# Per-token square sums for the RMS norms: tile reduction moved from VectorE/GpSimd onto the TensorE ones-matmul

A Trainium2 kernel in raw Bass, reviewed for correctness before it was run.

## The reference

~~~python
import jax, jax.numpy as jnp
from jax import lax
import numpy as np
import math
D_MODEL = 1024
BATCH = 1
SEQ = 256
DEPTH = 4
CHUNK = 64
QBLOCK = 128
ROPE_THETA = 10000.0
EPS = 1e-6
N_MIXERS = 3
N_A = (DEPTH + 2) // 3
N_B = (DEPTH + 1) // 3
N_C = DEPTH // 3
A_WIDTH = D_MODEL
CONV_WIDTH = 3
B_HEADS = 16
B_HEAD_DIM = 64
B_WIDTH = B_HEADS * B_HEAD_DIM
IDX_HEADS = 8
IDX_DIM = 64
IDX_ROPE_DIM = 32
TOPK_MAX = 256
B_IN_COLS = 4 * B_WIDTH + IDX_HEADS * IDX_DIM + IDX_DIM + IDX_HEADS
C_HEADS = 16
C_Q_LORA = 384
C_KV_LORA = 256
C_NOPE = 64
C_ROPE = 32
C_V = 64
C_QK = C_NOPE + C_ROPE
C_WIDTH = C_HEADS * C_V
C_IN_COLS = C_Q_LORA + C_KV_LORA + C_ROPE + C_WIDTH
def rmsnorm(x, g):
    xf = x.astype(jnp.float32)
    y = xf * lax.rsqrt(jnp.mean(xf * xf, axis=-1, keepdims=True) + EPS)
    return (y * g.astype(jnp.float32)).astype(x.dtype)
def rope(x, pos):
    d = x.shape[-1]
    half = d // 2
    inv = ROPE_THETA ** (-jnp.arange(half, dtype=jnp.float32) / half)
    ang = pos.astype(jnp.float32)[..., None] * inv
    cos = jnp.cos(ang)[:, :, None, :]
    sin = jnp.sin(ang)[:, :, None, :]
    xf = x.astype(jnp.float32)
    x1, x2 = xf[..., :half], xf[..., half:]
    out = jnp.concatenate([x1 * cos - x2 * sin, x2 * cos + x1 * sin], axis=-1)
    return out.astype(x.dtype)
def chunk_visible(q_pos, k_pos):
    return (k_pos // CHUNK)[None, :] <= (q_pos // CHUNK)[:, None]
def short_conv_mixer(xn, w_in, conv_w, conv_b, w_out):
    bg, cg, hv, z = jnp.split(xn @ w_in, 4, axis=-1)
    u = cg * hv
    y = lax.conv_general_dilated(
        u, conv_w[:, None, :].astype(u.dtype), window_strides=(1,),
        padding=[(CONV_WIDTH - 1, 0)], dimension_numbers=("NWC", "WIO", "NWC"),
        feature_group_count=A_WIDTH) + conv_b
    return (bg * y * jax.nn.silu(z)) @ w_out
def dsa_mixer(xn, positions, w_in, q_norm, k_norm, w_out):
    bsz, seq, _ = xn.shape
    cuts = np.cumsum([B_WIDTH, B_WIDTH, B_WIDTH, B_WIDTH, IDX_HEADS * IDX_DIM, IDX_DIM]).tolist()
    q, k, v, z, qi, ki, wi = jnp.split(xn @ w_in, cuts, axis=-1)
    q = rope(rmsnorm(q.reshape(bsz, seq, B_HEADS, B_HEAD_DIM), q_norm), positions)
    k = rope(rmsnorm(k.reshape(bsz, seq, B_HEADS, B_HEAD_DIM), k_norm), positions)
    v = v.reshape(bsz, seq, B_HEADS, B_HEAD_DIM)
    qi = qi.reshape(bsz, seq, IDX_HEADS, IDX_DIM)
    qi = jnp.concatenate([rope(qi[..., :IDX_ROPE_DIM], positions), qi[..., IDX_ROPE_DIM:]], axis=-1)
    ki = ki[:, :, None, :]
    ki = jnp.concatenate([rope(ki[..., :IDX_ROPE_DIM], positions), ki[..., IDX_ROPE_DIM:]], axis=-1)[:, :, 0, :]
    wi = wi * (IDX_HEADS ** -0.5 * IDX_DIM ** -0.5)
    topk = min(TOPK_MAX, seq // 4)
    nb = seq // QBLOCK
    scale = B_HEAD_DIM ** -0.5
    def blocks(t):
        return t.reshape((bsz * nb, QBLOCK) + t.shape[2:])
    bidx = jnp.repeat(jnp.arange(bsz, dtype=jnp.int32), nb)
    qstart = jnp.tile(jnp.arange(nb, dtype=jnp.int32) * QBLOCK, bsz)
    k_pos = jnp.arange(seq, dtype=jnp.int32)
    def attend(args):
        q_b, qi_b, w_b, b, q0 = args
        k_b, v_b, ki_b = k[b], v[b], ki[b]
        rel = jax.nn.relu(jnp.einsum("qhd,sd->qhs", qi_b, ki_b).astype(jnp.float32))
        score = jnp.einsum("qh,qhs->qs", w_b.astype(jnp.float32), rel)
        q_pos = q0 + jnp.arange(QBLOCK, dtype=jnp.int32)
        score = jnp.where(chunk_visible(q_pos, k_pos), score, -jnp.inf)
        top_val, top_idx = lax.top_k(score, topk)
        valid = jnp.isfinite(top_val)
        k_sel = k_b[top_idx]
        v_sel = v_b[top_idx]
        logits = jnp.einsum("qhd,qkhd->qhk", q_b, k_sel).astype(jnp.float32) * scale
        logits = jnp.where(valid[:, None, :], logits, -jnp.inf)
        p = jax.nn.softmax(logits, axis=-1).astype(v_sel.dtype)
        return jnp.einsum("qhk,qkhd->qhd", p, v_sel)
    o = lax.map(attend, (blocks(q), blocks(qi), blocks(wi), bidx, qstart))
    o = o.reshape(bsz, seq, B_WIDTH)
    return (o * jax.nn.silu(z)) @ w_out
def dense_chunk_attention(q, k, v, scale):
    bsz, seq, heads, dqk = q.shape
    nb = seq // QBLOCK
    qb = q.reshape(bsz, nb, QBLOCK, heads, dqk).transpose(1, 0, 2, 3, 4)
    starts = jnp.arange(nb, dtype=jnp.int32) * QBLOCK
    k_pos = jnp.arange(seq, dtype=jnp.int32)
    def attend(args):
        q_b, q0 = args
        logits = jnp.einsum("bqhd,bshd->bhqs", q_b, k).astype(jnp.float32) * scale
        mask = chunk_visible(q0 + jnp.arange(QBLOCK, dtype=jnp.int32), k_pos)
        logits = jnp.where(mask[None, None], logits, -jnp.inf)
        p = jax.nn.softmax(logits, axis=-1).astype(v.dtype)
        return jnp.einsum("bhqs,bshd->bqhd", p, v)
    o = lax.map(attend, (qb, starts))
    return o.transpose(1, 0, 2, 3, 4).reshape(bsz, seq, heads, v.shape[-1])
def mla_mixer(xn, positions, w_in, q_lat_norm, kv_lat_norm, w_uq, w_ukv, q_norm, k_norm, w_out):
    bsz, seq, _ = xn.shape
    cuts = np.cumsum([C_Q_LORA, C_KV_LORA, C_ROPE]).tolist()
    cq, ckv, kr, z = jnp.split(xn @ w_in, cuts, axis=-1)
    q = (rmsnorm(cq, q_lat_norm) @ w_uq).reshape(bsz, seq, C_HEADS, C_QK)
    kv = (rmsnorm(ckv, kv_lat_norm) @ w_ukv).reshape(bsz, seq, C_HEADS, C_NOPE + C_V)
    k_nope, v = kv[..., :C_NOPE], kv[..., C_NOPE:]
    k = jnp.concatenate([k_nope, jnp.broadcast_to(kr[:, :, None, :], (bsz, seq, C_HEADS, C_ROPE))], axis=-1)
    q = rmsnorm(q, q_norm)
    k = rmsnorm(k, k_norm)
    q = jnp.concatenate([q[..., :C_NOPE], rope(q[..., C_NOPE:], positions)], axis=-1)
    k = jnp.concatenate([k[..., :C_NOPE], rope(k[..., C_NOPE:], positions)], axis=-1)
    o = dense_chunk_attention(q, k, v, C_QK ** -0.5).reshape(bsz, seq, C_WIDTH)
    return (o * jax.nn.silu(z)) @ w_out
def first_inputs(seed: int = 0) -> dict:
    key = jax.random.key(seed)
    ks = iter(jax.random.split(key, 32))
    f32 = jnp.float32
    def dense(shape, fan_in):
        return jax.random.normal(next(ks), shape, f32) * fan_in ** -0.5
    def gain(shape):
        return 1.0 + 0.02 * jax.random.normal(next(ks), shape, f32)
    x = jax.random.normal(next(ks), (BATCH, SEQ, D_MODEL), f32)
    offset = jax.random.randint(next(ks), (BATCH,), 0, 64, dtype=jnp.int32) * CHUNK
    positions = offset[:, None] + jnp.arange(SEQ, dtype=jnp.int32)[None, :]
    return {
        "x": x,
        "positions": positions,
        "a_norm": gain((N_A, D_MODEL)),
        "a_w_in": dense((N_A, D_MODEL, 4 * A_WIDTH), D_MODEL),
        "a_conv_w": dense((N_A, CONV_WIDTH, A_WIDTH), CONV_WIDTH),
        "a_conv_b": 0.02 * jax.random.normal(next(ks), (N_A, A_WIDTH), f32),
        "a_w_out": dense((N_A, A_WIDTH, D_MODEL), A_WIDTH),
        "b_norm": gain((N_B, D_MODEL)),
        "b_w_in": dense((N_B, D_MODEL, B_IN_COLS), D_MODEL),
        "b_q_norm": gain((N_B, B_HEAD_DIM)),
        "b_k_norm": gain((N_B, B_HEAD_DIM)),
        "b_w_out": dense((N_B, B_WIDTH, D_MODEL), B_WIDTH),
        "c_norm": gain((N_C, D_MODEL)),
        "c_w_in": dense((N_C, D_MODEL, C_IN_COLS), D_MODEL),
        "c_q_lat_norm": gain((N_C, C_Q_LORA)),
        "c_kv_lat_norm": gain((N_C, C_KV_LORA)),
        "c_w_uq": dense((N_C, C_Q_LORA, C_HEADS * C_QK), C_Q_LORA),
        "c_w_ukv": dense((N_C, C_KV_LORA, C_HEADS * (C_NOPE + C_V)), C_KV_LORA),
        "c_q_norm": gain((N_C, C_QK)),
        "c_k_norm": gain((N_C, C_QK)),
        "c_w_out": dense((N_C, C_WIDTH, D_MODEL), C_WIDTH),
    }
def first_block(x, positions, a_norm, a_w_in, a_conv_w, a_conv_b, a_w_out,
              b_norm, b_w_in, b_q_norm, b_k_norm, b_w_out,
              c_norm, c_w_in, c_q_lat_norm, c_kv_lat_norm, c_w_uq, c_w_ukv, c_q_norm, c_k_norm, c_w_out):
    for i in range(DEPTH):
        kind, j = i % N_MIXERS, i // N_MIXERS
        if kind == 0:
            y = short_conv_mixer(rmsnorm(x, a_norm[j]), a_w_in[j], a_conv_w[j], a_conv_b[j], a_w_out[j])
        elif kind == 1:
            y = dsa_mixer(rmsnorm(x, b_norm[j]), positions, b_w_in[j], b_q_norm[j], b_k_norm[j], b_w_out[j])
        else:
            y = mla_mixer(rmsnorm(x, c_norm[j]), positions, c_w_in[j], c_q_lat_norm[j], c_kv_lat_norm[j],
                          c_w_uq[j], c_w_ukv[j], c_q_norm[j], c_k_norm[j], c_w_out[j])
        x = x + y
    return x
DEPTH_2 = 2
N_MIXERS_2 = 2
EXPAND = 2
D_INNER = EXPAND * D_MODEL
POOL_WINDOWS = (2, 4, 8, 16)
N_POOL_GROUPS = len(POOL_WINDOWS)
POOL_GROUP_DIM = D_INNER // N_POOL_GROUPS
SB_HEADS = 16
SB_QK_DIM = 64
SB_V_DIM = D_INNER // SB_HEADS
SB_QK_WIDTH = SB_HEADS * SB_QK_DIM
Q_BLOCK = 128
RMS_EPS = 1e-6
N_POOL_LAYERS = (DEPTH_2 + 1) // 2
N_SB_LAYERS = DEPTH_2 // 2
def rms_norm(x, g):
    x32 = x.astype(jnp.float32)
    inv = lax.rsqrt(jnp.mean(x32 * x32, axis=-1, keepdims=True) + RMS_EPS)
    return (x32 * inv * g.astype(jnp.float32)).astype(x.dtype)
def causal_pool_minus_self(u, window):
    S = u.shape[1]
    u32 = u.astype(jnp.float32)
    c = jnp.cumsum(u32, axis=1)
    c_shift = jnp.pad(c, ((0, 0), (window, 0), (0, 0)))[:, :S]
    count = jnp.minimum(jnp.arange(S) + 1, window).astype(jnp.float32)
    mean = (c - c_shift) / count[None, :, None]
    return (mean - u32).astype(u.dtype)
def pooling_mixer(u, w_in, w_group, scale, w_out):
    B, S, _ = u.shape
    proj = u @ w_in
    xb, z = jnp.split(proj, 2, axis=-1)
    xg = xb.reshape(B, S, N_POOL_GROUPS, POOL_GROUP_DIM)
    pooled = jnp.stack(
        [causal_pool_minus_self(xg[:, :, gi], w) for gi, w in enumerate(POOL_WINDOWS)],
        axis=2)
    mixed = jnp.einsum('bsgi,gio->bsgo', pooled, w_group).reshape(B, S, D_INNER)
    y = mixed * scale * jax.nn.silu(z)
    return y @ w_out
def stick_breaking_attention(q, k, v):
    S = q.shape[2]
    scale = 1.0 / math.sqrt(q.shape[-1])
    n_blocks = S // Q_BLOCK
    outs = []
    for bi in range(n_blocks):
        q_lo = bi * Q_BLOCK
        k_len = q_lo + Q_BLOCK
        qb = q[:, :, q_lo:q_lo + Q_BLOCK].astype(jnp.float32)
        kb = k[:, :, :k_len].astype(jnp.float32)
        vb = v[:, :, :k_len].astype(jnp.float32)
        z = jnp.einsum('bhqd,bhkd->bhqk', qb, kb) * scale
        q_pos = q_lo + jnp.arange(Q_BLOCK)
        k_pos = jnp.arange(k_len)
        mask = k_pos[None, :] < q_pos[:, None]
        log_beta = jax.nn.log_sigmoid(z)
        log_om = jnp.where(mask, jax.nn.log_sigmoid(-z), 0.0)
        later = lax.cumsum(log_om, axis=3, reverse=True) - log_om
        a = jnp.where(mask, jnp.exp(log_beta + later), 0.0)
        outs.append(jnp.einsum('bhqk,bhkd->bhqd', a, vb))
    return jnp.concatenate(outs, axis=2).astype(v.dtype)
def stick_breaking_mixer(u, w_in, w_out):
    B, S, _ = u.shape
    proj = u @ w_in
    q, k, v, z = jnp.split(
        proj, [SB_QK_WIDTH, 2 * SB_QK_WIDTH, 2 * SB_QK_WIDTH + D_INNER], axis=-1)
    q = q.reshape(B, S, SB_HEADS, SB_QK_DIM).transpose(0, 2, 1, 3)
    k = k.reshape(B, S, SB_HEADS, SB_QK_DIM).transpose(0, 2, 1, 3)
    v = v.reshape(B, S, SB_HEADS, SB_V_DIM).transpose(0, 2, 1, 3)
    o = stick_breaking_attention(q, k, v)
    o = o.transpose(0, 2, 1, 3).reshape(B, S, D_INNER)
    y = o * jax.nn.silu(z)
    return y @ w_out
def second_inputs(seed: int = 0) -> dict:
    key = jax.random.key(seed)
    ks = jax.random.split(key, 10)
    f32 = jnp.float32
    x = jax.random.normal(ks[0], (BATCH, SEQ, D_MODEL), f32)
    norm_g = 1.0 + 0.02 * jax.random.normal(ks[1], (DEPTH_2, D_MODEL), f32)
    pool_w_in = jax.random.normal(ks[2], (N_POOL_LAYERS, D_MODEL, 2 * D_INNER), f32) * D_MODEL ** -0.5
    pool_w = jax.random.normal(ks[3], (N_POOL_LAYERS, N_POOL_GROUPS, POOL_GROUP_DIM, POOL_GROUP_DIM), f32) * POOL_GROUP_DIM ** -0.5
    pool_scale = 1.0 + 0.02 * jax.random.normal(ks[4], (N_POOL_LAYERS, D_INNER), f32)
    pool_w_out = jax.random.normal(ks[5], (N_POOL_LAYERS, D_INNER, D_MODEL), f32) * D_INNER ** -0.5
    sb_w_in = jax.random.normal(ks[6], (N_SB_LAYERS, D_MODEL, 2 * SB_QK_WIDTH + 2 * D_INNER), f32) * D_MODEL ** -0.5
    sb_w_out = jax.random.normal(ks[7], (N_SB_LAYERS, D_INNER, D_MODEL), f32) * D_INNER ** -0.5
    norm_f = 1.0 + 0.02 * jax.random.normal(ks[8], (D_MODEL,), f32)
    return {"x": x, "norm_g": norm_g, "pool_w_in": pool_w_in, "pool_w": pool_w,
            "pool_scale": pool_scale, "pool_w_out": pool_w_out, "sb_w_in": sb_w_in,
            "sb_w_out": sb_w_out, "norm_f": norm_f}
def second_block(x, norm_g, pool_w_in, pool_w, pool_scale, pool_w_out, sb_w_in, sb_w_out, norm_f):
    h = x
    for i in range(DEPTH_2):
        u = rms_norm(h, norm_g[i])
        j = i // N_MIXERS_2
        if i % N_MIXERS_2 == 0:
            h = h + pooling_mixer(u, pool_w_in[j], pool_w[j], pool_scale[j], pool_w_out[j])
        else:
            h = h + stick_breaking_mixer(u, sb_w_in[j], sb_w_out[j])
    return rms_norm(h, norm_f)
def setup_inputs(seed=0):
    out = dict(first_inputs(seed))
    for name, value in second_inputs(seed + 1).items():
        if name != "x":
            out[name + "_2"] = value
    return out
def reference(
    x, positions, a_norm, a_w_in, a_conv_w, a_conv_b, a_w_out, b_norm, b_w_in, b_q_norm,
    b_k_norm, b_w_out, c_norm, c_w_in, c_q_lat_norm, c_kv_lat_norm, c_w_uq, c_w_ukv, c_q_norm,
    c_k_norm, c_w_out, norm_g_2, pool_w_in_2, pool_w_2, pool_scale_2, pool_w_out_2, sb_w_in_2,
    sb_w_out_2, norm_f_2,
):
    x = first_block(
        x, positions, a_norm, a_w_in, a_conv_w, a_conv_b, a_w_out, b_norm, b_w_in, b_q_norm,
        b_k_norm, b_w_out, c_norm, c_w_in, c_q_lat_norm, c_kv_lat_norm, c_w_uq, c_w_ukv,
        c_q_norm, c_k_norm, c_w_out,
    )
    return second_block(
        x, norm_g_2, pool_w_in_2, pool_w_2, pool_scale_2, pool_w_out_2, sb_w_in_2, sb_w_out_2,
        norm_f_2,
    )
_drawn_inputs = setup_inputs
def setup_inputs(seed=0):
    import zlib
    import numpy as np
    out = dict(_drawn_inputs(seed))
    spreads = {}
    factors = {'b_norm': 2.781,
     'b_q_norm': 8.0,
     'b_k_norm': 8.0,
     'c_norm': 8.0,
     'c_q_lat_norm': 8.0,
     'c_kv_lat_norm': 8.0,
     'c_q_norm': 8.0,
     'c_k_norm': 8.0,
     'norm_g_2': 4.042,
     'pool_scale_2': 7.192,
     'norm_f_2': 2.712}
    for name, (base, spread) in spreads.items():
        noise = np.random.default_rng([zlib.crc32(name.encode()), seed]).standard_normal(out[name].shape)
        drawn = base * np.exp(spread * noise) if base else spread * noise
        out[name] = __import__('jax').numpy.asarray(drawn.astype(out[name].dtype))
    for name, factor in factors.items():
        out[name] = (out[name] * factor).astype(out[name].dtype)
    return out
~~~

## The kernel before

This version passed the check below.

Parts that the change does not touch are left out, as marked.

~~~python
from contextlib import ExitStack
import numpy as np
import concourse.bass as bass
from concourse import mybir
F32 = mybir.dt.float32
F32R = mybir.dt.float32r
I32 = mybir.dt.int32
ACT = mybir.ActivationFunctionType
ALU = mybir.AluOpType
ds = bass.ds
P = 128
D = 1024
T = 256
NK = D // P
NT = T // P
SLOT = 4096
EPS = 1e-6
NEG = -1.0e30
HIDDEN = -1.0e38
TAKEN = -3.0e38
TOPK = 64
HEADS = 16
W384 = 384
MAGIC = 12582912.0
TWO_PI = (6.28125, 0.0019350051879882812, float(np.float32(2 * np.pi - 6.28125 - 0.0019350051879882812)))
PI_SAFE = 3.1415925
A0, B0, C0, A1, P0, S0, END = 0, 10, 22, 36, 46, 62, 78
G_A, G_CW, G_CB, G_B, G_C, G_N2, G_NF = 0, 16, 64, 80, 88, 96, 112
G_QL, G_KVL, G_BQ, G_BK, G_CQ, G_CK, G_PS = 120, 123, 125, 126, 127, 128, 129
G_COLS = 145
C_ID, C_ONE, C_TRI, C_RB, C_RI, C_SEL1, C_SEL2, C_INV = 0, 128, 256, 384, 512, 640, 671, 701
C_COLS = 703
# ... lines 33 to 71 left out
def build(nc, a, out):
    ctx = ExitStack()
    with ctx:
# ... lines 75 to 84 left out
        wlo = [put(f"wlo{i}", [P, SLOT], F32R) for i in range(2)]
        xT = put("xT", [P, NK, T])
        xh_at = base[0]
        xh, xl = put("xh", [P, NK, T], F32R), put("xl", [P, NK, T], F32R)
        yh_at = base[0]
        yh, yl = put("yh", [P, NK, T], F32R), put("yl", [P, NK, T], F32R)
        sqx = at("sqx", [P, 2 * NK, T], F32, xh_at)
        sqy = at("sqy", [P, 2 * NK, T], F32, yh_at)
        arena_at = base[0]
        arena = put("arena", [P, 48, T])
        tile_bytes = 4 * T
        y2h = at("y2h", [P, NK, T], F32R, arena_at)
        y2l = at("y2l", [P, NK, T], F32R, arena_at + 8 * tile_bytes)
        ySh = at("ySh", [P, NK, T], F32R, arena_at + 32 * tile_bytes)
        ySl = [at(f"ySl{i}", [P, 4, T], F32R, arena_at + 8 * i * tile_bytes) for i in range(2)]
        pad = [at(f"pad{i}", [P, 4, T + 16], F32, arena_at + (16 + 5 * i) * tile_bytes) for i in range(3)]
# ... lines 101 to 117 left out
        G = put("G", [P, G_COLS])
# ... lines 119 to 138 left out
        acc = ctx.enter_context(nc.psum_tensor("acc", [P, 4, 512], F32))
        aux = ctx.enter_context(nc.psum_tensor("aux", [P, 4, 512], F32))
        sems = {}
        def sem(name):
            if name not in sems:
                sems[name] = ctx.enter_context(nc.semaphore(name))
# ... lines 145 to 160 left out
        ORDER = (2, 3, 1, 0)
        POOL_UNITS = [("x", 0), ("z", 0), ("x", 1), ("mix", 0), ("z", 1), ("x", 2), ("mix", 1), ("z", 2), ("x", 3),
# ... lines 163 to 176 left out
        FILLERS = (("v", 1), ("z", 1), ("z", 2), ("v", 2), ("z", 3), ("v", 3))
        FILL = [(f, 4 * half, 4) for f in range(6) for half in range(2)]
        FILLED = (2, 4, 6, 8, 10, 12)
# ... lines 180 to 285 left out
        def _(act):
            me = Chain(act, sem("act_chain"))
            A = nc.scalar.activation
# ... lines 289 to 307 left out
            def renorm(m, gain):
                if gain is not None:
                    for n in range(NK):
                        act.wait_ge(sem("x_ready"), 4 * m + n // 2 + 1)
                        A(xh[:, n, :], xT[:, n, :], ACT.Copy, scale=G[:, gain + n:gain + n + 1])\
                            .then_inc(sem("xh_ready"), 1)
                        if m == 0 and n == 3:
                            act.wait_ge(sem("first_half"), 64)
                            split_half(0, 0, half_cut(0)[0])
# ... lines 317 to 319 left out
                for n in range(2):
                    act.wait_ge(sem("x_ready"), 4 * m + 2 * n + 2)
                    A(arena[:, 4 * n:4 * n + 4, :], xT[:, 4 * n:4 * n + 4, :], ACT.Square)\
                        .then_inc(sem("sq_ready"), 1)
            def root(m):
                act.wait_ge(sem("ms_ready"), m + 1)
# ... lines 326 to 520 left out
            for i in range(HEADS + 1):
# ... lines 522 to 539 left out
                if i < 14:
                    split_quarter(S0 + 7 + i // 2, i % 2 * 2 + 1)
                if i - 1 in FILLED and FILLERS[FILLED.index(i - 1)][0] == "z":
                    n = FILLERS[FILLED.index(i - 1)][1]
                    silu(32 + 4 * n, 4, 9 + n)
# ... lines 545 to 555 left out
        def _(dve):
            me = Chain(dve, sem("dve_chain"))
            V = nc.vector
            TT, TS, STT = V.tensor_tensor, V.tensor_scalar, V.scalar_tensor_tensor
# ... lines 560 to 564 left out
                    dve.wait_ge(hi_ready, 2 * u + 1 + q // 2)
                c = half_cut(u)[1] // 4
                c = slice(c * q, c * q + c)
                ins = TT(wlo[u % 2][:, c], raw[u % 2][:, c], whi[u % 2][:, c].bitcast(F32), ALU.subtract)
                if q % 2:
                    ins.then_inc(lo_ready, 1)
            def split(u, part=(0, 1)):
                cut, end = half_cut(u)
                if 0 in part:
                    dve.wait_ge(hi_ready, 2 * u + 1)
                    split_half(u % 2, 0, cut)
                if 1 in part:
                    dve.wait_ge(hi_ready, 2 * u + 2)
                    split_half(u % 2, cut, end)
            def renorm(m, gain):
                if m == 0:
                    dve.wait_ge(sem("x_psum"), 1)
                for c in range(5):
                    if c < 4:
                        if m and c < 3:
                            dve.wait_ge(sem("out_bank"), 3 * (m - 1) + c + 1)
                        elif m:
                            dve.wait_ge(unit_done, (A0, B0, C0, A1, P0, S0, END)[m])
                        dst = xT[:, 2 * c:2 * c + 2, :]
                        src = aux[:, c, :].rearrange("p (n t) -> p n t", n=2)
                        if m == 0:
                            V.tensor_copy(dst, src).then_inc(sem("x_ready"), 1)
                        else:
                            TT(dst, src, dst, ALU.add).then_inc(sem("x_ready"), 1)
                    if c and gain is not None:
                        dve.wait_ge(sem("x_ready"), 4 * m + c)
                        for n in (2 * c - 2, 2 * c - 1):
                            dve.wait_ge(sem("xh_ready"), 8 * m + n + 1)
                            STT(xl[:, n, :], xT[:, n, :], G[:, gain + n:gain + n + 1], xh[:, n, :].bitcast(F32),
                                ALU.mult, ALU.subtract).then_inc(sem("xl_ready"), 1)
                    if c and m == 6:
                        dve.wait_ge(sem("x_ready"), 4 * m + c)
                        for n in (2 * c - 2, 2 * c - 1):
                            TS(arena[:, 40 + n, :], xT[:, n, :], G[:, G_NF + n:G_NF + n + 1], None, ALU.mult)\
                                .then_inc(sem("xg_ready"), 1)
                    if m == 0 and c in (2, 4):
                        split(0, (c // 4,))
            def token_squares(m):
                dve.wait_ge(sem("sq_ready"), 2 * m + 2)
                me.link(TT(arena[:, 0:4, :], arena[:, 0:4, :], arena[:, 4:8, :], ALU.add))
                me.link(TT(arena[:, 0:2, :], arena[:, 0:2, :], arena[:, 2:4, :], ALU.add))
                TT(arena[:, 0, :], arena[:, 0, :], arena[:, 1, :], ALU.add).then_inc(sem("sq_sum"), 1)
            def newton(x, ms, t):
                me.link(TT(t, x, x, ALU.mult))
                me.link(STT(t, t, -0.5, ms, ALU.mult, ALU.mult))
                return STT(x, t, 1.5, x, ALU.add, ALU.mult)
            def factor(m, square=False, spread=True):
                dve.wait_ge(sem("ssq_done"), m + 1)
                TS(rT[:, 0:2], aux[:, 0, 0:2], 1.0 / D, EPS, ALU.mult, ALU.add).then_inc(sem("ms_ready"), 1)
                dve.wait_ge(sem("ms_ready"), m + 1)
                dve.wait_ge(sem("sd_ready"), m + 1)
                me.link(V.reciprocal(rT[:, 4:6], rT[:, 2:4]))
                newton(rT[:, 4:6], rT[:, 0:2], rT[:, 6:8]).then_inc(sem("rt_ready"), 1)
                if not spread:
                    return
                dve.wait_ge(sem("r_psum"), m + 1)
                me.link(V.tensor_copy(r[:, :], aux[:, 1, 0:T]))
                if square:
                    TT(r2[:, :], r[:, :], r[:, :], ALU.mult).then_inc(sem("r2_ready"), 1)
            def two(ap):
                return ap.rearrange("p (n t) -> p n t", n=2)
            rb = r[:, :].rearrange("p (n t) -> p n t", n=1).broadcast_to([P, 2, T])
            def take(u, t, name, scale=None, s=None):
                dve.wait_ge(unit_done, u + 1)
                for c in range(2):
                    src, dst = two(acc[:, 2 * (u % 2 if s is None else s) + c, :]), arena[:, t + 2 * c:t + 2 * c + 2, :]
                    if scale is None:
                        ins = TT(dst, src, rb, ALU.mult)
                    else:
                        ins = STT(dst, src, scale, rb, ALU.mult, ALU.mult)
                ins.then_inc(sem(name), 1)
            dve.wait_ge(sem("ga_psum"), 1)
            me.link(V.tensor_copy(G[:, 0:16], acc[:, 3, 0:16]))
            renorm(0, G_A)
            split(1)
            token_squares(0)
            dve.wait_ge(sem("g_psum"), 1)
            V.tensor_copy(G[:, 16:G_COLS], aux[:, 2, 16:G_COLS]).then_inc(sem("g_ready"), 1)
            dve.wait_ge(sem("g_ready"), 1)
            factor(0, square=True)
            def conv_layer(u0, j2, k):
                cgS, u0t, zr, bgr, sz, c1, g, yA = (arena[:, n, :] for n in (10, 11, 12, 13, 14, 15, 16, 17))
                w0 = G_CW + 24 * j2
                def col(n, j):
                    return G[:, ds(j + n, 1)]
                def step(b, j, u):
                    dve.wait_ge(unit_done, u + 1)
                    TT(zr, acc_tile(b, 3), r[:, :], ALU.mult).then_inc(sem("zr_ready"), 1)
                    dve.wait_ge(sem("cg_ready"), j + (8 * k + 1))
                    TT(u0t, cgS, acc_tile(b, 2), ALU.mult).then_inc(sem("u0_ready"), 1)
                    TT(bgr, acc_tile(b, 0), r[:, :], ALU.mult).then_inc(sem("acc_free"), 1)
                    dve.wait_ge(hi_ready, u * 2 + 5)
                    split_half(b, 0, SLOT // 2)
                    dve.wait_ge(sem("u_ready"), j + (8 * k + 1))
                    me.link(TS(c1, upad[:, 2:T + 2], col(w0 + 16, j), col(G_CB + 8 * j2, j), ALU.mult, ALU.add))
                    me.link(STT(c1, upad[:, 1:T + 1], col(w0 + 8, j), c1, ALU.mult, ALU.add))
                    me.link(STT(c1, upad[:, 0:T], col(w0, j), c1, ALU.mult, ALU.add))
                    dve.wait_ge(hi_ready, u * 2 + 6)
                    split_half(b, SLOT // 2, SLOT)
                    dve.wait_ge(sem("gate_ready"), j + (8 * k + 1))
                    TT(yA, c1, g, ALU.mult).then_inc(sem("y_ready"), 1)
                for b in range(2):
                    step(b, b, u0 + b)
                with dve.Fori(1, 4) as i:
                    me.enter(i, 1, 6)
                    for b in range(2):
                        step(b, i * 2 + b, i * 2 + (u0 + b))
                me.leave(3)
            conv_layer(A0, 0, 0)
            split(A0 + 10)
            renorm(1, G_B)
            split(B0 + 1)
            factor(1)
            take(B0, 32, "idx_raw")
            split(B0 + 2)
            u = B0 + 1
            dve.wait_ge(unit_done, u + 1)
            TT(arena[:, 36, :], acc_tile(1, 0), r[:, :], ALU.mult).then_inc(sem("idx_raw"), 1)
# ... lines 688 to 708 left out
            def head_factor(n, dst, sums, coef, addend, post, const):
                dve.wait_ge(sem("ssq_heads"), n)
                for t in range(NT):
                    c = slice(HEADS * t, HEADS * t + HEADS)
                    ins = TS(mean[:, c], sums[:, c], coef[:, t:t + 1],
                             addend if isinstance(addend, float) else addend[:, t:t + 1], ALU.mult, ALU.add)
                ins.then_inc(sem("hms_ready"), 1)
                dve.wait_ge(sem("hms_ready"), n)
# ... lines 717 to 732 left out
            ALL = slice(0, P)
# ... lines 734 to 738 left out
            for h in range(8):
                dve.wait_ge(sem("idx_relu"), h + 1)
                for t, (lo, hi) in enumerate(((0, P), (P, W384))):
# ... lines 742 to 745 left out
                    else:
                        ins = STT(score[:, lo:hi], src[:, lo:hi], w, score[:, lo:hi], ALU.mult, ALU.add)
                    if t == 0:
                        ins.then_inc(sem("idx_half"), 1)
# ... lines 750 to 758 left out
            def top64(lo, hi):
                s = score[:, lo:hi]
                me.link(STT(s, mask[:, lo:hi], HIDDEN / NEG, s, ALU.mult, ALU.add))
                for _ in range(TOPK // 8):
                    me.link(V.max(top8[:, :], s))
# ... lines 764 to 787 left out
            def gate(t, z0, bank, n):
                dve.wait_ge(sem("pv_done"), n)
                dve.wait_ge(sem("z_ready"), 2 if z0 == 24 else 4)
                dve.wait_ge(sem("yl_ready"), gate_n[0])
                TT(ytmp[:, :], acc[:, bank, 0:T], arena[:, z0 + t, :], ALU.mult).then_inc(sem("y_ready"), 1)
                gate_n[0] += 1
            gate_n = [8]
            def softmax_heads(layer, bias, z0, last_out):
                h0 = HEADS * layer
                for i in range(HEADS + 4):
                    if i < HEADS:
# ... lines 799 to 802 left out
                        for n, (lo, hi) in enumerate(((0, P), (P, W384))):
                            ins = V.tensor_tensor_reduce(L[:, lo:hi], S[:, lo:hi], bias[:, lo:hi], -1.0, 3.0e38,
                                                         ALU.add, ALU.min, st[:, n:n + 1])
                        me.link(ins)
                        by = fq.rearrange("p (t h) -> p h t", t=NT)[:, i, :]
                        TT(st[:, 0:2], st[:, 0:2], by, ALU.mult).then_inc(sem("logits"), 1)
                    if 1 <= i <= HEADS:
# ... lines 810 to 815 left out
                        ins.then_inc(sem("p_ready"), 1)
                    if i >= 5 and i % 2:
                        t = (i - 5) // 2
                        gate(t, z0, t % 2, h0 + 2 * t + 2)
# ... lines 820 to 844 left out
            for n, width in ((0, 384), (2, 256)):
                me.link(STT(cf[:, LMEAN + n:LMEAN + n + 2], aux[:, 1, 66 + n:68 + n], 1.0 / width,
                            cf[:, LSCR:LSCR + 2], ALU.mult, ALU.mult))
            TS(cf[:, LMEAN:LMEAN + 4], cf[:, LMEAN:LMEAN + 4], EPS, None, ALU.add).then_inc(sem("lms_ready"), 1)
            me.link(TS(cf[:, KR96:KR96 + 2], aux[:, 1, 64:66], 1 / 96, EPS, ALU.mult, ALU.add))
            dve.wait_ge(sem("lms_ready"), 1)
            rope_sin(K4, sinI, 1)
# ... lines 852 to 904 left out
            def pool_y_low(g):
# ... lines 906 to 908 left out
                TT(lo[:, rows, :], arena[:, 39:43, :], hi[:, rows, :].bitcast(F32), ALU.subtract)\
                    .then_inc(sem("yl_ready"), 1)
            for i, (kind, g) in enumerate(POOL_UNITS):
                dve.wait_ge(unit_done, P0 + i + 1)
# ... lines 913 to 920 left out
                elif kind == "z":
                    split(P0 + i + 2)
                    if g:
                        pool_y_low(g - 1)
                        dve.wait_ge(sem("yl_ready"), 32 + g)
                    for c in range(2):
                        ins = TT(arena[:, 39 + 2 * c:41 + 2 * c, :], psum[c], rb, ALU.mult)
# ... lines 928 to 955 left out
            for i in range(HEADS + 3):
                if 1 <= i <= HEADS:
                    h = i - 1
                    dve.wait_ge(sem("ln_ready"), h + 1)
                    l = work[:, 2 + h % 2, :]
                    STT(l, work[:, h % 2, :], 0.0, l, ALU.max, ALU.add).then_inc(sem("sp_ready"), 1)
                if i < HEADS:
                    dve.wait_ge(sem("z_psum"), i + 1)
                    if i >= 2:
                        dve.wait_ge(sem("a_ready"), i - 1)
                    TT(work[:, i % 2, :], aux[:, i % 2, 0:W384], mask[:, :], ALU.add).then_inc(sem("zs_ready"), 1)
                if i in FILLED:
                    kind, n = FILLERS[FILLED.index(i)]
# ... lines 969 to 977 left out
                if i >= 3:
                    h = i - 3
                    dve.wait_ge(sem("sb_pv"), h + 1)
                    dve.wait_ge(sem("z_ready"), 9 + h // 4)
                    dve.wait_ge(sem("yl_ready"), gate_n[0])
                    TT(ytmp[:, :], acc[:, h % 2, 0:T], arena[:, 32 + h, :], ALU.mult).then_inc(sem("y_ready"), 1)
                    gate_n[0] += 1
# ... lines 985 to 996 left out
        def _(pool):
            TT, TS = nc.gpsimd.tensor_tensor, nc.gpsimd.tensor_scalar
            me = Chain(pool, sem("pool_chain"))
            nc.gpsimd.memset(grow[:, :, :], 1.0).then_inc(sem("grow_clear"), 1)
            pool.dma_start(table[:, 3, :].bitcast(I32), a["positions"].broadcast_to([P, T]))\
                .then_inc(sem("pos_in"), 16)
            pool.dma_start(mask[:, :], a["chunk_mask"]).then_inc(sem("mask_in"), 16)
            pool.dma_start(head_sel[:, :], a["head_sel"]).then_inc(sem("sel_in"), 16)
            yl_n = [0]
            def y_low(dst, src, high):
                yl_n[0] += 1
                pool.wait_ge(sem("yh_ready"), yl_n[0])
                TT(dst, src, high.bitcast(F32), ALU.subtract).then_inc(sem("yl_ready"), 1)
            def conv_layer(k):
                cgS, u0t, zr, bgr, sz, c1, g, yA = (arena[:, n, :] for n in (10, 11, 12, 13, 14, 15, 16, 17))
                if k == 1:
                    pool.wait_ge(sem("x_ready"), 13)
                    pool.dma_start(count[:, :], a["counts"].broadcast_to([P, 4 * T])).then_inc(sem("count_in"), 16)
                me.link(nc.gpsimd.memset(upad[:, 0:2], 0.0))
                pool.wait_ge(sem("r2_ready"), k + 1)
                y0 = yl_n[0]
                with pool.Fori(0, 8) as j:
                    pool.wait_ge(sem("u0_ready"), j + (8 * k + 1))
                    TT(upad[:, 2:T + 2], u0t, r2[:, :], ALU.mult).then_inc(sem("u_ready"), 1)
                    pool.wait_ge(sem("acc_free"), j + (8 * k + 1))
                    pool.wait_ge(sem("sz_ready"), j + (8 * k + 1))
                    TT(g, bgr, sz, ALU.mult).then_inc(sem("gate_ready"), 1)
                    pool.wait_ge(sem("yh_ready"), j + (y0 + 1))
                    TT(yl[:, ds(j, 1), :], yA, yh[:, ds(j, 1), :].bitcast(F32), ALU.subtract)\
                        .then_inc(sem("yl_ready"), 1)
                yl_n[0] += 8
            pool.wait_ge(sem("pos_in"), 16)
            pool.wait_ge(sem("cst_in"), 16)
            me.link(nc.gpsimd.tensor_copy(arena[:, 24, :], table[:, 3, :].bitcast(I32)))
            def angles(n):
                ang = arena[:, 25, :]
                me.link(TS(ang, arena[:, 24, :], cst[:, C_INV + n:C_INV + n + 1], None, ALU.mult))
                for s, quarter in ((0, 0.25), (1, 0.0)):
                    k_, w_ = arena[:, 26, :], work[:, 2 * n + s, 0:T]
                    me.link(TS(k_, ang, float(1 / (2 * np.pi)), quarter, ALU.mult, ALU.add))
                    me.link(TS(k_, k_, MAGIC, None, ALU.add))
                    me.link(TS(k_, k_, MAGIC, None, ALU.subtract))
                    src, part_ = ang, arena[:, 27, :]
                    for part in TWO_PI:
                        me.link(TS(part_, k_, -part, None, ALU.mult))
                        me.link(TT(w_, src, part_, ALU.add))
                        src = w_
                    if quarter:
                        me.link(TS(w_, w_, float(np.pi / 2), None, ALU.add))
                    TS(w_, w_, -PI_SAFE, PI_SAFE, ALU.max, ALU.min).then_inc(sem("angle_ready"), 1)
            def token_squares(m):
                pool.wait_ge(sem("sq_ready"), 2 * m + 2)
                me.link(TT(arena[:, 0:4, :], arena[:, 0:4, :], arena[:, 4:8, :], ALU.add))
                me.link(TT(arena[:, 0:2, :], arena[:, 0:2, :], arena[:, 2:4, :], ALU.add))
                TT(arena[:, 0, :], arena[:, 0, :], arena[:, 1, :], ALU.add).then_inc(sem("sq_sum"), 1)
            angles(1)
            conv_layer(0)
            token_squares(1)
            angles(0)
            rope_n = [0]
            def rope(tiles, cos, rows, use):
                n = rope_n[0]
                by = cos[rows].rearrange("p (n t) -> p n t", n=1).broadcast_to(list(tiles.shape))
                pool.wait_ge(sem("side_psum"), use + 1)
                me.link(TT(tiles, tiles, by, ALU.mult))
                pool.wait_ge(sem("side_used"), use + 1)
                TT(tiles, tiles, sin_part[n % 2][rows, 0:tiles.shape[1], :], ALU.add).then_inc(sem("rope_done"), 1)
                rope_n[0] += 1
            ALL, K4, Q4 = slice(0, P), slice(64, 96), slice(0, 96)
            pool.wait_ge(sem("table_ready"), 2)
            for n in range(3):
                rope(arena[:, 32 + 2 * n:min(34 + 2 * n, 37), :], table[:, 2, :], ALL, n)
            pool.wait_ge(sem("table_ready"), 4)
            for n in range(8):
                rope(arena[:, 2 * n:2 * n + 2, :], table[:, 0, :], ALL, 3 + n)
            def y_parts(hi, lo):
                pool.wait_ge(sem("y_ready"), yl_n[0] + 1)
                nc.gpsimd.tensor_copy(hi, ytmp[:, :]).then_inc(sem("yh_ready"), 1)
                y_low(lo, ytmp[:, :], hi)
            def attention_low():
                for t in range(NK):
                    y_parts(yh[:, t, :], yl[:, t, :])
            attention_low()
            token_squares(2)
            rope(arena[K4, 39:40, :], table[:, 2, :], K4, 15)
            pool.wait_ge(sem("rope_done"), 12)
            nc.gpsimd.tensor_copy(arena[K4, 16:32, :], arena[K4, 39:40, :].broadcast_to([32, 16, T]))\
                .then_inc(sem("kr_spread"), 1)
            for n in range(8):
                rope(arena[K4, 2 * n:2 * n + 2, :], table[:, 2, :], K4, 16 + n + (4 if n >= 6 else 0))
            attention_low()
            token_squares(3)
            conv_layer(1)
            token_squares(4)
            for i in range(3):
                ins = nc.gpsimd.memset(pad[i][:, :, 0:16], 0.0)
            ins.then_inc(sem("pad_clear"), 1)
            mid = slice(16, 16 + T)
            pool.wait_ge(sem("pad_clear"), 1)
            for g in range(4):
                pool.wait_ge(sem("xb_taken"), 2 * g + 2)
                src = 0
                for n in range(ORDER[g] + 1):
                    w, lo = 2 ** n, 2 ** (n + 1) - 1
                    dst = 1 + n % 2
                    me.link(TT(pad[dst][:, :, lo:16 + T], pad[src][:, :, lo:16 + T],
                               pad[src][:, :, lo - w:16 + T - w], ALU.add))
                    src = dst
                inv = count[:, T * ORDER[g]:T * ORDER[g] + T].rearrange("p (n t) -> p n t", n=1).broadcast_to([P, 4, T])
                pool.wait_ge(sem("count_in"), 16)
                me.link(TT(pad[src][:, :, mid], pad[src][:, :, mid], inv, ALU.mult))
                TT(pad[2][:, :, mid], pad[src][:, :, mid], pad[0][:, :, mid], ALU.subtract).then_inc(sem("pooled"), 1)
                pool.wait_ge(sem("ph_ready"), g + 1)
                TT(pl[:, :, :], pad[2][:, :, mid], ph[:, :, :].bitcast(F32), ALU.subtract).then_inc(sem("pl_ready"), 1)
                pool.wait_ge(sem("pl_ready"), g + 1)
            yl_n[0] += 4
            token_squares(5)
            pool.dma_start(mask[:, :], a["stick_mask"]).then_inc(sem("stick_in"), 16)
            for h in range(HEADS):
                hi, lo = (yh[:, h], yl[:, h]) if h < 8 else (ySh[:, h - 8], ySl[h // 4 - 2][:, h % 4])
                y_parts(hi, lo)
            pool.wait_ge(sem("stick_in"), 16)
        @block.tensor
        def _(pe):
            def mm(out_, lhsT, rhs, start, stop=False):
                return nc.tensor.matmul(out_, lhsT, rhs, start=start, stop=stop, skip_group_check=True)
            def three(out_, wh, wl, h, l, start):
                mm(out_, wh, h, start)
                mm(out_, wh, l, False)
                return mm(out_, wl, h, False)
            def w_view(u, k, c):
                return (whi[u % 2][:, 0:k * c].rearrange("p (k c) -> p k c", k=k),
                        wlo[u % 2][:, 0:k * c].rearrange("p (k c) -> p k c", k=k))
            def unit(u, tiles, h, l, before=None, k0=0, first=True, part=None):
                K, C = unit_shape(u)
                wh, wl = w_view(u, K, C)
                ka, kn = part or (0, K)
                for k in range(ka, ka + kn):
                    if k == 0:
                        pe.wait_ge(lo_ready, 2 * u + 1)
                    if k == (K + 1) // 2:
                        pe.wait_ge(lo_ready, 2 * u + 2)
                    if before:
                        before(k)
                    for n, (o, c, m) in enumerate(tiles):
                        ins = three(o, wh[:, k, c:c + m], wl[:, k, c:c + m], h[:, k0 + k, :], l[:, k0 + k, :],
                                    first and k == 0 and n % 2 == 0)
                if ka + kn == K:
                    ins.then_inc(unit_done, 1)
            def in_tiles(s):
                return [(acc_tile(s, n), P * n, P) for n in range(4)]
            def x_wait(m):
                def before(k):
                    pe.wait_ge(sem("xl_ready"), 8 * m + k + 1)
                    if k == 6 and m == 0:
                        transpose_parameters()
                        pe.wait_ge(sem("cst_in"), 16)
                return before
            def square_sums(m):
                if m < 6:
                    pe.wait_ge(sem("sq_sum"), m + 1)
                for n in range(1 if m < 6 else NK):
                    if m == 6 and n % 4 == 0:
                        pe.wait_ge(sem("sq_ready"), 2 * m + 1 + n // 4)
                    for t in range(NT):
                        ins = mm(aux[:, 0, t:t + 1], arena[:, n, t * P:t * P + P], ones[:, 0:1],
                                 n == 0 and t == 0)
                ins.then_inc(sem("ssq_done"), 1)
            def spread_late(m):
                def before(k):
                    if k == 4:
                        spread(m)
                return before
            def spread(m):
                pe.wait_ge(sem("rt_ready"), m + 1)
                for t in range(NT):
                    ins = mm(aux[:, 1, t * P:t * P + P], rT[:, 4 + t:5 + t].broadcast_to([P, P]), ident, True)
                ins.then_inc(sem("r_psum"), 1)
            def out_unit(u, k0, h, l, wait, first):
                unit(u, [(aux_tile(n), P * n, P) for n in range(NK)], h, l, wait, k0=k0, first=first)
            def last_out_unit(u, k0, h, l, before):
                wh, wl = w_view(u, 4, 1024)
                pe.wait_ge(lo_ready, 2 * u + 2)
                before()
                for n in range(NK):
                    c = slice(P * n, P * n + P)
                    for k in range(4):
                        ins = three(aux_tile(n), wh[:, k, c], wl[:, k, c], h[:, k0 + k, :], l[:, k0 + k, :], False)
                    if n % 2 and n < NK - 1:
                        ins.then_inc(sem("out_bank"), 1)
                ins.then_inc(unit_done, 1)
            pe.wait_ge(sem("ident_in"), 16)
            pe.wait_ge(sem("x_in"), 32)
            for n in range(NK):
                for t in range(NT):
                    ins = nc.tensor.transpose(aux_tile(n)[:, t * P:t * P + P], xrow[:, t, n * P:n * P + P], ident)
            ins.then_inc(sem("x_psum"), 1)
            pe.wait_ge(sem("a_norm_in"), 16)
            nc.tensor.transpose(acc[:, 3, 0:16], grow[0:16, 0, :], ident[0:16, 0:16]).then_inc(sem("ga_psum"), 1)
            def transpose_parameters():
                pe.wait_ge(sem("grow_in"), 16 * 16)
                pe.wait_ge(sem("x_ready"), 3)
                nc.tensor.transpose(aux[:, 2, 0:P], grow[:, 0, :], ident)
                nc.tensor.transpose(aux[:, 2, P:P + 18], grow[0:18, 1, :], ident[0:18, 0:18]).then_inc(sem("g_psum"), 1)
            def out_pair(u, y0):
                out_unit(u, 0, yh, yl, lambda kt: pe.wait_ge(sem("yl_ready"), y0 + kt + 1), True)
                last_out_unit(u + 1, 4, yh, yl, lambda: pe.wait_ge(sem("yl_ready"), y0 + 8))
            def conv_layer(u0, m, k, y0):
                unit(u0, in_tiles(0), xh, xl, x_wait(m))
# ... lines 1206 to 1208 left out
                with pe.Fori(1, 4) as i:
                    for b in range(2):
                        pe.wait_ge(sem("acc_free"), i * 2 + (8 * k + b - 1))
                        for kt in range(8):
                            if kt in (0, 4):
                                pe.wait_ge(lo_ready, i * 4 + (2 * (u0 + b) + 1 + kt // 4))
                            for n in range(4):
                                ins = three(acc_tile(b, n), whv[b][:, kt, P * n:P * n + P],
                                            wlv[b][:, kt, P * n:P * n + P], xh[:, kt, :], xl[:, kt, :],
                                            kt == 0 and n % 2 == 0)
                        ins.then_inc(unit_done, 1)
                out_pair(u0 + 8, y0)
# ... lines 1221 to 1243 left out
            def token_sums(dst, squares, rows, by, first):
                n_by = by.shape[1]
                return [(dst[:, HEADS * t + n_by * i:HEADS * t + n_by * i + n_by],
                         squares[rows, i, t * P:t * P + P], by, first and t == 0 and i == 0)
                        for t in range(NT) for i in range(squares.shape[1])]
            def all_of(products):
# ... lines 1250 to 1252 left out
            def between(products, signal, first, each):
                def before(k):
                    for p in products[max(0, k - first) * each:max(0, k - first + 1) * each]:
                        ins = mm(*p)
                        if p is products[-1] and signal:
                            ins.then_inc(sem(signal), 1)
                return before
# ... lines 1260 to 1333 left out
            def softmax_heads(layer, q, k, v):
                h0 = HEADS * layer
                for i in range(HEADS + 3):
# ... lines 1337 to 1351 left out
                    if i >= 3:
                        h = i - 3
                        t, rows = h // 2, slice(64 * (h % 2), 64 * (h % 2) + 64)
                        pe.wait_ge(sem("pt_ready"), h0 + h + 1)
                        if h >= 4 and h % 2 == 0:
                            pe.wait_ge(sem("y_ready"), 8 + 8 * layer + t - 1)
                        o, PT = acc[rows, t % 2, :], work[:, 2 + h % 2, :]
# ... lines 1359 to 1373 left out
            sums = [(aux[:, 1, col + t:col + t + 1], arena[rows, n, t * P:t * P + P], ones[rows, 0:1],
                     col == 64 and t == 0)
                    for col, tiles, rows in ((64, (13,), K4), (66, (8, 9, 10), ALL), (68, (11, 12), ALL))
                    for t in range(NT) for n in tiles]
# ... lines 1378 to 1392 left out
            def ukv(n):
                u = C0 + 4 + n
                wh, wl = w_view(u, 2, 512)
                for k in range(2):
                    pe.wait_ge(lo_ready, 2 * u + 1 + k)
                    for i in range(4):
                        c = slice(P * i, P * i + 64)
                        three(acc_tile(n % 2, i)[K64], wh[:, k, c], wl[:, k, c], yh[:, 3 + k, :], yl[:, 3 + k, :],
                              k == 0 and i % 2 == 0)
                if n:
                    taken("v_ready", 4 + n)
                for k in range(2):
                    vh, vl = (w[:, k, :].rearrange("p (h c) -> p h c", h=4)[:, :, 64:128] for w in (wh, wl))
                    for t in range(NT):
                        tok = slice(t * P, t * P + P)
                        ins = three(aux[:, 0, T * t:T * t + T], yh[:, 3 + k, tok], yl[:, 3 + k, tok], vh, vl,
                                    k == 0 and t == 0)
                ins.then_inc(unit_done, 1)
            def k_sums(n):
# ... lines 1412 to 1463 left out
            for h in range(3):
                src = (yh, yl) if h < 2 else (y2h, y2l)
                out_unit(P0 + 12 + h, 4 * (h % 2), *src,
                         lambda kt, h=h: pe.wait_ge(sem("yl_ready"), 32 + h + 1), h == 0)
            last_out_unit(P0 + 15, 4, y2h, y2l, lambda: pe.wait_ge(sem("yl_ready"), 36))
            unit(S0, in_tiles(0), xh, xl, x_wait(5))
            square_sums(5)
# ... lines 1471 to 1516 left out
            for h in range(3):
                hi, lo = (yh[:, 4 * h:4 * h + 4], yl[:, 4 * h:4 * h + 4]) if h < 2 else (ySh[:, 0:4], ySl[0])
                out_unit(S0 + 12 + h, 0, hi, lo,
                         lambda kt, h=h: pe.wait_ge(sem("yl_ready"), 36 + 4 * h + kt + 1), h == 0)
            last_out_unit(S0 + 15, 0, ySh[:, 4:8], ySl[1], lambda: pe.wait_ge(sem("yl_ready"), 52))
            square_sums(6)
            pe.wait_ge(sem("y_ready"), 52)
# ... lines 1524 to 1530 left out
_INS = ["x", "positions", "a_norm", "a_w_in", "a_conv_w", "a_conv_b", "a_w_out", "b_norm", "b_w_in", "b_q_norm",
# ... lines 1532 to 1534 left out
_FLAT = ["a_norm", "a_conv_w", "a_conv_b", "b_norm", "c_norm", "c_q_lat_norm", "c_kv_lat_norm", "norm_g_2",
         "pool_scale_2", "norm_f_2"]
def kernel(**inputs):
# ... lines 1538 to 1545 left out
    a = {name: nc.dram_tensor("in_" + name, v.shape, mybir.dt.from_np(v.dtype), kind="ExternalInput").ap()
         for name, v in arrays.items()}
    out = nc.dram_tensor("out", (1, T, D), F32, kind="ExternalOutput").ap()
# ... lines 1549 to 1552 left out
~~~

## The change

For the six inner norms, the eight tiles of squared activations were folded into one tile by VectorE (first norm) or GpSimd (the others) before TensorE reduced over partitions. This version drops that folding. `square_sums` now accumulates all eight tiles in PSUM with ones-column matmuls, the path the last norm already used, gated directly on ScalarE's `sq_ready`. GpSimd gets an explicit wait on its own last `yl_ready` before it clears the pooling pads, since the removed helper used to stand between the two.

~~~diff
--- before.py
+++ after.py
@@ -603,13 +603,8 @@
                             TS(arena[:, 40 + n, :], xT[:, n, :], G[:, G_NF + n:G_NF + n + 1], None, ALU.mult)\
                                 .then_inc(sem("xg_ready"), 1)
                     if m == 0 and c in (2, 4):
                         split(0, (c // 4,))
-            def token_squares(m):
-                dve.wait_ge(sem("sq_ready"), 2 * m + 2)
-                me.link(TT(arena[:, 0:4, :], arena[:, 0:4, :], arena[:, 4:8, :], ALU.add))
-                me.link(TT(arena[:, 0:2, :], arena[:, 0:2, :], arena[:, 2:4, :], ALU.add))
-                TT(arena[:, 0, :], arena[:, 0, :], arena[:, 1, :], ALU.add).then_inc(sem("sq_sum"), 1)
             def newton(x, ms, t):
                 me.link(TT(t, x, x, ALU.mult))
                 me.link(STT(t, t, -0.5, ms, ALU.mult, ALU.mult))
                 return STT(x, t, 1.5, x, ALU.add, ALU.mult)
@@ -641,9 +636,8 @@
             dve.wait_ge(sem("ga_psum"), 1)
             me.link(V.tensor_copy(G[:, 0:16], acc[:, 3, 0:16]))
             renorm(0, G_A)
             split(1)
-            token_squares(0)
             dve.wait_ge(sem("g_psum"), 1)
             V.tensor_copy(G[:, 16:G_COLS], aux[:, 2, 16:G_COLS]).then_inc(sem("g_ready"), 1)
             dve.wait_ge(sem("g_ready"), 1)
             factor(0, square=True)
@@ -1043,16 +1037,10 @@
                         src = w_
                     if quarter:
                         me.link(TS(w_, w_, float(np.pi / 2), None, ALU.add))
                     TS(w_, w_, -PI_SAFE, PI_SAFE, ALU.max, ALU.min).then_inc(sem("angle_ready"), 1)
-            def token_squares(m):
-                pool.wait_ge(sem("sq_ready"), 2 * m + 2)
-                me.link(TT(arena[:, 0:4, :], arena[:, 0:4, :], arena[:, 4:8, :], ALU.add))
-                me.link(TT(arena[:, 0:2, :], arena[:, 0:2, :], arena[:, 2:4, :], ALU.add))
-                TT(arena[:, 0, :], arena[:, 0, :], arena[:, 1, :], ALU.add).then_inc(sem("sq_sum"), 1)
             angles(1)
             conv_layer(0)
-            token_squares(1)
             angles(0)
             rope_n = [0]
             def rope(tiles, cos, rows, use):
                 n = rope_n[0]
@@ -1076,19 +1064,17 @@
             def attention_low():
                 for t in range(NK):
                     y_parts(yh[:, t, :], yl[:, t, :])
             attention_low()
-            token_squares(2)
             rope(arena[K4, 39:40, :], table[:, 2, :], K4, 15)
             pool.wait_ge(sem("rope_done"), 12)
             nc.gpsimd.tensor_copy(arena[K4, 16:32, :], arena[K4, 39:40, :].broadcast_to([32, 16, T]))\
                 .then_inc(sem("kr_spread"), 1)
             for n in range(8):
                 rope(arena[K4, 2 * n:2 * n + 2, :], table[:, 2, :], K4, 16 + n + (4 if n >= 6 else 0))
             attention_low()
-            token_squares(3)
             conv_layer(1)
-            token_squares(4)
+            pool.wait_ge(sem("yl_ready"), yl_n[0])
             for i in range(3):
                 ins = nc.gpsimd.memset(pad[i][:, :, 0:16], 0.0)
             ins.then_inc(sem("pad_clear"), 1)
             mid = slice(16, 16 + T)
@@ -1109,9 +1095,8 @@
                 pool.wait_ge(sem("ph_ready"), g + 1)
                 TT(pl[:, :, :], pad[2][:, :, mid], ph[:, :, :].bitcast(F32), ALU.subtract).then_inc(sem("pl_ready"), 1)
                 pool.wait_ge(sem("pl_ready"), g + 1)
             yl_n[0] += 4
-            token_squares(5)
             pool.dma_start(mask[:, :], a["stick_mask"]).then_inc(sem("stick_in"), 16)
             for h in range(HEADS):
                 hi, lo = (yh[:, h], yl[:, h]) if h < 8 else (ySh[:, h - 8], ySl[h // 4 - 2][:, h % 4])
                 y_parts(hi, lo)
@@ -1152,12 +1137,10 @@
                         transpose_parameters()
                         pe.wait_ge(sem("cst_in"), 16)
                 return before
             def square_sums(m):
-                if m < 6:
-                    pe.wait_ge(sem("sq_sum"), m + 1)
-                for n in range(1 if m < 6 else NK):
-                    if m == 6 and n % 4 == 0:
+                for n in range(NK):
+                    if n % 4 == 0:
                         pe.wait_ge(sem("sq_ready"), 2 * m + 1 + n // 4)
                     for t in range(NT):
                         ins = mm(aux[:, 0, t:t + 1], arena[:, n, t * P:t * P + P], ones[:, 0:1],
                                  n == 0 and t == 0)
~~~

## The check

The check is the build for the chip, then a run in the instruction-level simulator with its race detector on. The run must end, and the outputs must be finite and agree with the reference within bounds. The ways it can end:

A. it passes
B. a data race: two accesses to the same memory (SBUF, PSUM or DRAM) that nothing orders, a PSUM bank conflict among them
C. a semaphore race: a wait that different increments can meet, or an increment or clear that is not ordered with a wait and can change what the wait sees
D. deadlock or hang: instructions wait on each other for ever, whether the build finds the cycle, the simulator stops, or the run times out
E. NaN or inf turns up in an output or on the way
F. wrong values: finite, but they differ from the reference by more than the check allows
G. a read of memory that was never written or still holds another tile's data, or an access out of bounds
H. the build refuses the kernel: no space, an operand or instruction that the hardware rules do not allow, or a check of the builder such as low-precision accumulation
I. the chip stops the program with an error

## The review, before the run

**Semaphore counts.** ScalarE's `renorm` raises `sq_ready` twice per norm, so norm m ends at 2m+2. `square_sums` waits for `2 * m + 1 + n // 4`: 2m+1 before tiles 0–3 and 2m+2 before tiles 4–7. These match the two Square writes, `arena[:, 4 * n:4 * n + 4, :]`. ScalarE is the only incrementer. `sq_sum` loses its producers and its only visible waiter together. The old chain was `sq_ready` → `sq_sum` → TensorE, so dropping its middle adds no wait cycle.

**PSUM accumulation.** The start flag is set only at `n == 0 and t == 0`. That clears the bits of aux bank 0. Column 1's first matmul then overwrites, and tiles 1–7 accumulate in both columns. This agrees with the has_written rules on the Trainium skill's PSUM page. Norm 6 already ran this code in a passing kernel. Operands are fp32, so numerics change only in summation order.

**Bank 0 reuse.** TensorE may now start at 2m+1 instead of after 2m+2. ScalarE's first Square waits for `x_ready` 4m+2, so VectorE has finished reading aux banks 0 and 1. Later residual reads use banks 2 and 3. The copy of G reads bank 2. No collision.

**Squares overwritten while TensorE reads them.** TensorE now reads `arena` tiles 0–7 rather than tile 0.
- VectorE writes to those tiles follow `factor(m)`, which waits for `ssq_done`, attached to the last matmul.
- ScalarE's `root(m)` waits for `ms_ready`, which follows `ssq_done`.
- GpSimd's ropes on tiles 0–15 wait for `side_psum`, which TensorE raises later in its program.
- The conv layers' slices of `arena` are tiles 10–17 and the pads use tiles 16–30.
- `y2h` and `ySl[0]` are filled only after the factors of their own layers.
- The next Square into these tiles follows `x_ready`, hence later TensorE output units.

At norm 5, `y2h[:, 4:8]` occupies tiles 4–7. The second Square waits for `x_ready` 24, whose VectorE add waits for `unit_done` ≥ S0, so the last output unit has finished.

**Ordering GpSimd lost: pad clear.** This place deserves the least trust. `pad[0]` starts at tile 16, and its four row heads fall in tiles 16–19, over `g` (16) and `yA` (17) of the second conv layer.
- GpSimd's own last read of `yA` is covered by `pool.wait_ge(sem("yl_ready"), yl_n[0])`. Here `yl_n[0]` is 8+8+8+8 = 32.
- ScalarE's read of `yA` precedes `yh_ready`, which GpSimd waits for in the last trip.
- VectorE's read of `g` is the instruction that raises `y_ready`, upstream of that `yh_ready`.
- VectorE's own `yl_ready` increments in `pool_y_low` need the mix units, hence pooled data produced after this wait. They cannot satisfy 32 early.

**Other places where GpSimd now runs ahead.**
- `angles(0)` touches tiles 24–27 and `work` rows 0–1, idle in the first conv layer.
- `rope(... 39:40 ...)` still waits for `side_psum` 16.
- `conv_layer(1)` keeps its own `x_ready` 13 wait before the `count` DMA and the `upad` memset. That follows `out_bank` 7, so layer C's attention is over.
- The `stick_mask` DMA is issued earlier. The chunk mask's last visible readers are VectorE's attention operations, before the `y_ready` values consumed in `attention_low`. GpSimd has since passed the whole pooling layer.

**Chains.** The removed `me.link` calls lay outside the `Fori` loops, so the `enter`/`leave` counts (six links per trip) keep their step. VectorE still drains through `g_ready` before `factor(0)`.

**Residual doubt.** A hidden `sq_sum` waiter would hang. A hidden alias of `mask`, `count` or `upad` could race now that GpSimd starts sooner. No visible line supports either.

Chances: A 91, B 4, C 1, D 2, E 0.3, F 0.7, G 0.5, H 0.4, I 0.1.

Forecast: A.

## The result

The version passed the check. It also gave the right result on a Trainium2 chip.

## An earlier try

An earlier version of this change failed with a data race:

~~~text
RaceCondition: Single-core race (core 0)
WRITE(pad0_68) without proper synchronization with prior op READ(arena_62) which is Pool instruction #178, but this WRITE is only synchronized with Pool instructions through #177.
Prior Instruction I-3848 :  PL TensorTensor out=[dt.float32r@yl_59_set:R[Pool_tmp_3855][[2048, 128], [1, 256]]] in=[dt.float32@arena_62_set+4352:[[12288, 128], [1, 256]], dt.float32@yh_58_set:R[Pool_tmp_3853][[2048, 128], [1, 256]]] op=AluOpType.subtract  update:S[yl_ready]++1
Current Instruction I-3859 :  PL Memset out=[dt.float32@pad0_68_set:[[1088, 128], [272, 4], [1, 16]]] mode=Const constant=0 
~~~

From that version to this one:

~~~diff
--- before.py
+++ after.py
@@ -1067,18 +1067,19 @@
             attention_low()
             rope(arena[K4, 39:40, :], table[:, 2, :], K4, 15)
             pool.wait_ge(sem("rope_done"), 12)
             nc.gpsimd.tensor_copy(arena[K4, 16:32, :], arena[K4, 39:40, :].broadcast_to([32, 16, T]))\
                 .then_inc(sem("kr_spread"), 1)
             for n in range(8):
                 rope(arena[K4, 2 * n:2 * n + 2, :], table[:, 2, :], K4, 16 + n + (4 if n >= 6 else 0))
             attention_low()
             conv_layer(1)
+            pool.wait_ge(sem("yl_ready"), yl_n[0])
             for i in range(3):
                 ins = nc.gpsimd.memset(pad[i][:, :, 0:16], 0.0)
             ins.then_inc(sem("pad_clear"), 1)
             mid = slice(16, 16 + T)
             pool.wait_ge(sem("pad_clear"), 1)
             for g in range(4):
                 pool.wait_ge(sem("xb_taken"), 2 * g + 2)
                 src = 0
                 for n in range(ORDER[g] + 1):
~~~

## Which parts matter

Each of these was run through the same check:

- the change without its part at lines 607 to 611 (from `def token_squares(m):`) of the kernel before: passed the check
- the change without its part at lines 1047 to 1054 (from `def token_squares(m):`) of the kernel before: failed with a data race ("RaceCondition: Single-core race (core 0) / READ(arena_62) without proper synchronization with prior op WRITE(arena_62) which is Pool instruction #58, but this READ is only synchronized with Pool instructions through #57. / Prior Instruction I-3619 :  PL TensorTensor wait:S[sq_ready]>=4 out=[dt.float32@arena_62_set:[[12288, 128], [1, 1024]]] in=[dt.float32@arena_62_set:[[12288, 128], [1, 1024]], dt.float32@arena_62_set+1024:[[12288, 128], [1, 1024]]] op=AluOpType.add  update:S[pool_chain]++1")

## Why

**Pad clear after the second conv layer.** This is the riskiest place, and the earlier try decides it. That version was the same change without the added wait, and the race detector stopped it. The prior operation was GpSimd's last kind of work in the conv loop, the subtract that raises `yl_ready`, reading `arena_62_set+4352`. Since 4352 / 256 = 17, that is tile 17, `yA`. The later operation was the memset of the `pad0` row heads.

`pad[0]` starts at tile 16, element 4096, and its rows are 272 elements apart. The heads start at elements 4096, 4368, 4640 and 4912, so the second one lies inside tile 17.

In the kernel before, `token_squares(4)` stood between the two. Its wait `pool.wait_ge(sem("sq_ready"), 2 * m + 2)` came after the last output unit on TensorE, which itself waits for `y0 + 8` on `yl_ready`. VectorE's residual add and ScalarE's Square followed that unit. Removing the fold removed this indirect order as well.

The final version replaces it with `pool.wait_ge(sem("yl_ready"), yl_n[0])`. The count there is 8 + 8 + 8 + 8 = 32: one conv layer, two attention layers, one conv layer. VectorE's `pool_y_low` increments belong to the pooling layer that follows. A value one lower would not cover the last subtract (not run).

**Folding and reading the same tiles.** `token_squares` added in place into tiles 0–3, and TensorE now reads all eight tiles on `sq_ready` alone. The run that kept GpSimd's helper and its `token_squares(1)` call failed. Its prior write is the first in-place add, with `wait:S[sq_ready]>=4`, which is 2·1 + 2. No wait in the new `square_sums` orders its reads of `arena` after that add. The tool text does not print the reader. `square_sums` is the likely one, because it no longer waits for `sq_sum`. So the new `square_sums` and the removal of the fold belong together. Had the race gone unreported, tile 0 could also have carried sums that tiles 1–7 add again, depending on timing (not run).

The run that kept only VectorE's `def token_squares(m):` passed. With its call gone, that definition is dead code. Keeping VectorE's call was not run.

**Counts.** ScalarE raises `sq_ready` twice per norm. TensorE waits for 2m + 1 before tile 0 and 2m + 2 before tile 4, and each matches one Square over four tiles. `ssq_done` still rises once per norm, on the last matmul, so `factor` keeps its count.

**PSUM.** The start flag is set only at `n == 0 and t == 0`. It clears the bank's bits, so the first matmul into the other column overwrites and the remaining ones accumulate, as the Trainium skill's page "PSUM — Partial Sum Buffer" states. The seventh norm already ran this loop in the passing kernel. ScalarE's first Square waits for `x_ready` 4m + 2, after VectorE has read aux banks 0 and 1. At norm 5 the order is stronger still: `unit(S0, in_tiles(0), xh, xl, x_wait(5))` precedes `square_sums(5)` and needs all eight `xl_ready` values of that norm.

**Tiles 0–7 after the read.** `factor` waits for `ssq_done` before VectorE goes on. Any VectorE writes to these tiles, the calls of `factor` after norm 1 and the increments of `side_psum` that GpSimd's ropes wait for are in lines left out, so there the pass is the evidence.

**Not settled.** The calls for norms 2, 3, 4 and 5 were not put back one by one. The final version passed with the one added wait, so the check asked for no other replacement of the old waits; no timing is shown.

## On a chip

This version also gave the right result on a Trainium2 chip, but one right run does not prove every ordering that depends on timing. Whether the earlier try would go wrong on a chip was not run: the Trainium skill's "GPSIMD Engine Reference" says consecutive Pool instructions are no barrier between the cores, yet the subtract and the memset both run over all 128 partitions, where each core serves its own sixteen. This rests on the reported chip result, that page and the printed instructions.

## The review in hindsight

The review was right, and the step that decided it was its paragraph on the pad clear: "This place deserves the least trust." It put the four row heads in tiles 16–19, over `g` and `yA`, and tied GpSimd's own last read of `yA` to the new wait with the count 8+8+8+8 = 32. The earlier try failed at exactly that pair of accesses. The review also ruled out early increments of `yl_ready` from `pool_y_low`, which the wait needs in order to mean what it says.

Two steps are thinner than they read. That the ropes' `side_psum` comes "later in its program" on TensorE rests on lines left out. "TensorE may now start at 2m+1" is correct as the semaphore bound, but at norm 5 the printed unit before `square_sums(5)` already makes it later. Neither changes the forecast.

## What to carry to other kernels

When a helper is removed from one engine's program, list what its waits ordered besides its own data. Here a wait on `sq_ready` also kept a memset behind an earlier read by the same engine, and the race detector did not accept program order on GpSimd in its place. When a consumer's wait moves to an earlier signal, look for every in-place step that ran between the two signals, because that wait no longer orders the consumer after it: leaving one such fold in the program gave a race.
